# A change to a kernel

A Trainium2 kernel in raw Bass. Each change is traced through the code before it is run; then its result is given, and at the end why.

## The inputs

From the reference program:

~~~python
D_MODEL = 1024
BATCH = 1
SEQ = 512
DEPTH = 2
HEAD_DIM = 64
N_GROUPS = 4
GROUP_WIDTH = D_MODEL // N_GROUPS
D_MIX = N_GROUPS * GROUP_WIDTH
A_Q_HEADS = GROUP_WIDTH // HEAD_DIM
A_KV_HEADS = 2
D_Q_HEADS = GROUP_WIDTH // HEAD_DIM
D_KV_HEADS = 2
B_HEADS = GROUP_WIDTH // HEAD_DIM
C_HEADS = GROUP_WIDTH // HEAD_DIM
CONV_WIDTH = 3
WINDOW = 128
BLOCK = 128
GRID_W = 64
AXIS_DIM = HEAD_DIM // 2
ROPE_THETA = 10000.0
D_FF = 4 * D_MODEL
LN_EPS = 1e-5
RMS_EPS = 1e-6
DN_ALPHA = (2 * DEPTH) ** 0.25
DN_BETA = (8 * DEPTH) ** -0.25
NEG_INF = -1e30
SPLIT_SIZES = (
    A_Q_HEADS * HEAD_DIM, A_KV_HEADS * HEAD_DIM, A_KV_HEADS * HEAD_DIM,
    GROUP_WIDTH, GROUP_WIDTH, GROUP_WIDTH,
    GROUP_WIDTH,
    D_Q_HEADS * HEAD_DIM, D_KV_HEADS * HEAD_DIM, D_KV_HEADS * HEAD_DIM,
)
D_IN_PROJ = 2048
kernel_name = 'hymba_style_hybrid_encoder'
_drawn_inputs = setup_inputs
def setup_inputs(seed: int = 0) -> dict:
    key = jax.random.key(seed)
    ks = jax.random.split(key, 16)
    f32 = jnp.float32
    nrm = lambda k, shape: jax.random.normal(k, shape, dtype=f32)
    return {
        'x': nrm(ks[0], (BATCH, SEQ, D_MODEL)),
        'ln_in_g': 1.0 + 0.02 * nrm(ks[1], (D_MODEL,)),
        'ln_in_b': 0.02 * nrm(ks[2], (D_MODEL,)),
        'w_in': nrm(ks[3], (DEPTH, D_MODEL, D_IN_PROJ)) * D_MODEL ** -0.5,
        'conv_w': nrm(ks[4], (DEPTH, CONV_WIDTH, GROUP_WIDTH)) * CONV_WIDTH ** -0.5,
        'sink': 0.5 * nrm(ks[5], (DEPTH, A_Q_HEADS)),
        'qn_g': 1.0 + 0.02 * nrm(ks[6], (DEPTH, HEAD_DIM)),
        'kn_g': 1.0 + 0.02 * nrm(ks[7], (DEPTH, HEAD_DIM)),
        'grp_g': 1.0 + 0.02 * nrm(ks[8], (DEPTH, D_MIX)),
        'w_out': nrm(ks[9], (DEPTH, D_MIX, D_MODEL)) * (D_MIX ** -0.5) * DN_BETA,
        'ln1_g': 1.0 + 0.02 * nrm(ks[10], (DEPTH, D_MODEL)),
        'ln1_b': 0.02 * nrm(ks[11], (DEPTH, D_MODEL)),
        'w1': nrm(ks[12], (DEPTH, D_MODEL, D_FF)) * (D_MODEL ** -0.5) * DN_BETA,
        'w2': nrm(ks[13], (DEPTH, D_FF, D_MODEL)) * (D_FF ** -0.5) * DN_BETA,
        'ln2_g': 1.0 + 0.02 * nrm(ks[14], (DEPTH, D_MODEL)),
        'ln2_b': 0.02 * nrm(ks[15], (DEPTH, D_MODEL)),
    }
def setup_inputs(seed=0):
    import zlib
    import numpy as np
    out = dict(_drawn_inputs(seed))
    spreads = {}
    factors = {'sink': 8.0, 'qn_g': 8.0, 'kn_g': 8.0, 'grp_g': 5.751}
    for name, (base, spread) in spreads.items():
        noise = np.random.default_rng([zlib.crc32(name.encode()), seed]).standard_normal(out[name].shape)
        drawn = base * np.exp(spread * noise) if base else spread * noise
        out[name] = __import__('jax').numpy.asarray(drawn.astype(out[name].dtype))
    for name, factor in factors.items():
        out[name] = (out[name] * factor).astype(out[name].dtype)
    return out
~~~

## The kernel

This version passes the check below. Parts that the changes do not touch are left out, as marked.

~~~python
import math
from contextlib import ExitStack
import numpy as np
import concourse.bass as bass
from concourse import mybir
F32 = mybir.dt.float32
F32R = mybir.dt.float32r
ALU = mybir.AluOpType
ACT = mybir.ActivationFunctionType
AX_X = mybir.AxisListType.X
P = 128
D_MODEL = 1024
SEQ = 512
DEPTH = 2
HEAD_DIM = 64
GROUP = 256
D_FF = 4 * D_MODEL
# ... lines 18 to 21 left out
LN_EPS = 1e-5
RMS_EPS = 1e-6
ALPHA = (2 * DEPTH) ** 0.25
A_HEADS = 4
TOK = SEQ // P
KT = D_MODEL // P
BANK = 512
BLOCK = 2048
RAW = 2
RING = 4
# ... lines 32 to 35 left out
CHUNKS = D_FF // D_MODEL
CHUNK_BLOCKS = 8
MLP0 = IN_BLOCKS + OUT_BLOCKS
BLOCKS = MLP0 + CHUNKS * CHUNK_BLOCKS
MLP_G0 = 48
HALF_TOK = SEQ // 2
HALF_KT = KT // 2
# ... lines 43 to 49 left out
CHUNK_ADDS = 14
LANDED = (MLP0 // RAW + 2 * CHUNKS, MLP0 // RAW + 3 * CHUNKS)
# ... lines 52 to 54 left out
HALF = SEQ // 2 + 1
COL_CONV, COL_GRP, COL_HEADS, COL_SINK = 0, 6, 10, 14
N_COLS = 18
# ... lines 58 to 64 stand in the diff
    conv_step=8, conv_out=2, group_square=4, square_added=2, square_sum=2,
    mix_hi=12, mix_lo=10, fourier_lo=2, square_mean=10, group_rstd=10,
    qk_turned=6, k_hi=4, k_lo=4, dq_copied=2, dq_hi=4, dq_lo=2, dq_moved=32, freq=2, freq_copied=2, mixed=2, sine_copied=2, folded=2, fourier_step=4, fourier_out=2,
    scores=UNITS, biased=16, row_max=UNITS, neg_max=UNITS, sink_exp=16, probs=UNITS, denom=4,
    inv_denom=8, head_out=8, out_square=8, mix_turned=8, prob_turned=UNITS, prob_copied=UNITS, attended=UNITS,
    added=4 * 8 + CHUNKS * CHUNK_ADDS, relu=32, hidden_square=32, hidden_sum=16 * CHUNKS, hidden_hi=12 * CHUNKS, hidden_lo=12 * CHUNKS,
# ... lines 71 to 75 left out
def unit(u):
    qb, j, kv = (u % 16) // 4, (u // 2) % 2, u % 2
    if u >= 16:
        return True, j, kv, qb, 0, TOK
# ... lines 80 to 85 stand in the diff
    return (step - 3) // 2 if step >= 3 and step % 2 else None
def quad_turned_in(step):
# ... lines 88 to 103 left out
def adds_before(k):
    return kind_before(k, "w")
def last_add(k):
    return max([adds_before(i) + 1 for i in range(k) if SIDE[i][0] == "w" and SIDE[i][2:] == SIDE[k][2:]], default=0)
def build(nc, x_in, w_in, cols_in, rows_in, qk_gain_in, rope_in, dist_in, dft_in, head_dft_in, ident_first_in, out):
    ctx = ExitStack()
    with ctx:
        sems = {}
# ... lines 112 to 116 left out
        def place(name, shape, dt=F32, at=None):
            size = 4 * math.prod(shape[1:])
            offset = top[0] if at is None else at
            t = nc.alloc_sbuf_tensor_at(name, list(shape), dt, offset=offset)
            if at is None:
                top[0] += (size + 31) // 32 * 32
                assert top[0] <= nc.sbuf_usable_end, (name, top[0])
            return t, offset
        x, _ = place("x", [P, TOK, D_MODEL])
        h_hi, at_hi = place("h_hi", [P, KT, SEQ], F32R)
        h_lo, at_lo = place("h_lo", [P, KT, SEQ], F32R)
        mix_hi, _ = place("mix_hi", [P, KT, SEQ], F32R, at=at_hi)
        mix_lo, _ = place("mix_lo", [P, KT, SEQ], F32R, at=at_lo)
        w_raw, _ = place("w_raw", [P, RAW, BLOCK])
        w_hi, _ = place("w_hi", [P, RING, BLOCK], F32R)
        w_lo, _ = place("w_lo", [P, RING, BLOCK], F32R)
        hid_hi, at_hid = place("hid_hi", [P, HALF_KT, 7, HALF_TOK], F32R)
        hid_lo, _ = place("hid_lo", [P, HALF_KT, 7, HALF_TOK], F32R)
# ... lines 135 to 145 left out
        ak_twice, _ = place("ak_twice", [P, TOK, GROUP], at=rest[0])
        dq = share("dq", [P, 2, SEQ])
        dq_lo, _ = place("dq_lo", [P, 2, SEQ], F32R, at=rest[0] - 4 * 2 * SEQ)
        dk_twice, _ = place("dk_twice", [P, TOK, GROUP], at=rest[0])
# ... lines 150 to 153 left out
        bz, _ = place("bz", [P, 2, SEQ], F32, at=at_bz)
        stage = share("stage", [P, STAGES, BANK])
        rest[0] = at_bz + 4 * 2 * SEQ
        head_out, _ = place("head_out", [P, 2, GROUP], F32, at=at_bz + 4 * SEQ)
        at_bo = rest[0]
        bo = share("bo", [P, 2, SEQ])
        dq_even, _ = place("dq_even", [P, 2, SEQ], F32R, at=at_bo)
        dk_hi, _ = place("dk_hi", [P, 2, SEQ], F32R, at=at_hid + 4 * TOK * (GROUP + P))
        co, _ = place("co", [P, 2, SEQ], F32, at=at_lo + 4 * 4 * SEQ)
        ak_hi, _ = place("ak_hi", [P, 2, SEQ], F32R, at=at_hi + 4 * 6 * SEQ)
        ak_lo, _ = place("ak_lo", [P, 2, SEQ], F32R, at=at_lo + 4 * 6 * SEQ)
        sqg, _ = place("sqg", [P, 2, SEQ], F32, at=at_y)
# ... lines 166 to 169 left out
        freq, _ = place("freq", [P, 2, BANK], F32, at=at_sqd)
        head_square, _ = place("head_square", [P, GROUP], F32, at=at_sqd)
        sine, _ = place("sine", [P, 2, SEQ - HALF], F32, at=at_sqd + 4 * 2 * BANK)
        rows, at_rows = place("rows", [P, 2 * D_MODEL])
        aq, _ = place("aq", [P, 2, 2, SEQ], F32R, at=at_rows)
        hid_sum, _ = place("hid_sum", [P, 4, HALF_TOK], F32, at=at_rows)
        qk_gain, _ = place("qk_gain", [P, QK])
        cols, _ = place("cols", [P, N_COLS])
        folded = share("folded", [P, TOK, GROUP])
        dist = share("dist", [P, 3 * P])
        dft, _ = place("dft", [P, TOK // 2, SEQ], F32, at=at_third)
        rope, _ = place("rope", [P, 2, TOK, HEAD_DIM], F32, at=at_third + 4 * (TOK // 2) * SEQ)
        head_dft, _ = place("head_dft", [P, 2, P], F32, at=at_third + 4 * ((TOK // 2) * SEQ + 2 * TOK * HEAD_DIM))
        ident_first, _ = place("ident_first", [P, P + 2 * KT])
        ident, first = ident_first[:, 0:P], ident_first[:, P:P + 2 * KT]
        ones, _ = place("ones", [P, 1])
# ... lines 186 to 194 stand in the diff
        qk_r, _ = place("qk_r", [P, TOK, QK_HEADS])
        mean_sq, _ = place("mean_sq", [P, 4, TOK])
        group_r, _ = place("group_r", [P, 4, TOK])
        mx, _ = place("mx", [P, 2])
        neg_mx, _ = place("neg_mx", [P, 2])
        p_sum, _ = place("p_sum", [P, 2, 4])
        sink_e, _ = place("sink_e", [P, 2, 4])
        den, _ = place("den", [P, 2, 4])
        inv, _ = place("inv", [P, 2, 4])
        head_ss, _ = place("head_ss", [P, 2])
# ... lines 205 to 223 left out
        def wait(eng, l, name, n):
            eng.wait_ge(sems[name], at_(l, name, n))
# ... lines 226 to 282 left out
                        sp.wait_ge(sems["w_lo"], operand(l, c, i + 1))
# ... lines 284 to 307 left out
                    sp.wait_ge(sems["w_lo"], operand(l, CHUNKS - 1, T3 + 1))
                    sp.dma_start(w_raw[:, 1, :], w_in[bass.ds((l + 1) * BLOCKS + 1, 1)].rearrange("a p n -> p (a n)")).then_inc(w_landed[1], 16)
                    sp.wait_ge(sems["w_lo"], operand(l, CHUNKS - 1, B21 + 1))
# ... lines 311 to 313 left out
                    sp.wait_ge(sems["normed"], DEPTH * PER_LAYER["normed"] + 2 * t + half + 1)
# ... lines 315 to 318 left out
        def _(pe):
# ... lines 320 to 364 left out
            with pe.Fori(0, DEPTH) as l:
# ... lines 366 to 463 left out
                def side(k):
                    item = SIDE[k]
                    b = bank[6 + k % 2]
                    if k < 2:
                        wait(pe, l, "k_lo", 2 + k + 1)
                    else:
                        before = SIDE[k - 2][0]
                        if before == "s":
                            wait(pe, l, "square_mean", kind_before(k - 2, "s") + 1)
                        else:
                            wait(pe, l, "added", adds_before(k - 2) + 1)
                    if item[0] == "s":
                        g = item[1]
                        wait(pe, l, "square_added", g + 1)
                        for t in range(TOK):
                            last = pe.matmul(b[:, t:t + 1], sqg[:, 0, t * P:(t + 1) * P], ones[:], start=True, stop=True)
                        last.then_inc(sems["square_sum"], 1)
                    elif item[0] == "w":
                        _, g, t, n = item
                        if (t, n) == (0, 0):
                            block_ready(l, IN_BLOCKS + g)
                        if g == 0:
                            wait(pe, l, "mix_lo", 2)
                        elif g == 1:
                            wait(pe, l, "fourier_lo", 2)
                        else:
                            wait(pe, l, "mix_lo", 2 + 4 * (g - 2) + t + 1)
                        for j in range(2):
                            c = 2 * g + j
                            last = three(b[:], mix_hi[:, c, t * P:(t + 1) * P], mix_lo[:, c, t * P:(t + 1) * P],
                                         *w_cols(IN_BLOCKS + g, j, D_MODEL, n * BANK, BANK), j == 0, j == 1)
                        last.then_inc(sems["products"], 1)
# ... lines 496 to 559 left out
                last_sides = list(sides_of(PAIRS))
# ... lines 561 to 570 left out
                def operand_ready(c, i):
                    pe.wait_ge(sems["w_lo"], operand(l, c, i + 1))
                def hidden_tile(c, m):
                    if m % 2 == 0:
                        operand_ready(c, m // 2)
                    for kt in range(KT):
                        last = hidden(m, kt, 0, TOK, kt == 0, kt == KT - 1)
                    last.then_inc(sems["products"], 1)
# ... lines 579 to 588 left out
                def halves(c, last_chunk):
                    def added(n):
                        pe.wait_ge(sems["added"], l * PER_LAYER["added"] + c * CHUNK_ADDS + (32 + n))
                    def hidden_ready(n):
                        pe.wait_ge(sems["hidden_lo"], l * 12 * CHUNKS + c * 12 + n)
                    operand_ready(c, B11)
                    for t in range(2):
                        pe.wait_ge(sems["relu"], l * 32 + c * KT + (6 + t + 1))
# ... lines 597 to 605 left out
                    for a, b, dst, first, n in ((S2, T2, 6, False, 1), (S4, B22, 4, False, 3), (A12, B21, 2, True, None),
                                                (S3, T3, 6, False, 5), (A22, T4, 6, False, 11)):
                        operand_ready(c, b)
                        for t in range(2):
                            if n is not None:
                                added(n + t)
# ... lines 612 to 615 left out
                                half_product(a, b, dst, t, kt, first)
                def hidden_early(m):
# ... lines 618 to 637 stand in the diff
                def chunk(c, last_chunk):
                    for m in range(8):
                        if m in (2, 6, 7):
                            pe.wait_ge(sems["added"], l * PER_LAYER["added"] + c * CHUNK_ADDS + (32 - CHUNK_ADDS + {2: 10, 6: 13, 7: 14}[m]))
                        hidden_tile(c, m)
                    halves(c, last_chunk)
                with pe.Fori(1, CHUNKS - 1) as c:
                    chunk(c, False)
                chunk(CHUNKS - 1, True)
        @block.scalar
        def _(act):
            act.dma_start(ident_first[:], ident_first_in).then_inc(ident_landed, 16)
            def split_part(l, b, part, raw=None):
                c = slice(part * PART, (part + 1) * PART)
                done = act.copy(w_hi[:, b % RING, c], (w_raw[:, b % RAW, :] if raw is None else raw)[:, c])
                done.then_inc(sems["w_hi" if part == PARTS - 1 else "w_hi_part"], 1)
            def split(l, b, released=None):
                act.wait_ge(w_landed[b % RAW], l * (16 * LANDED[b % RAW]) + 16 * (b // RAW + 1))
                if released is not None:
# ... lines 657 to 668 left out
            def split_in_chunk(l, c, i):
                if i in (T1, T2, T3, T4):
                    act.wait_ge(sems["w_sum"], l * (4 * CHUNKS) + c * 4 + ((T1, T2, T3, T4).index(i) + 1))
                elif i in (B22, B21):
                    act.wait_ge(third_landed, l * (48 * CHUNKS) + c * 48 + (16 if i == B22 else 32))
# ... lines 674 to 679 left out
            def split_of_next_chunk(l, c, i):
                if i == 0:
                    act.wait_ge(third_landed, l * (48 * CHUNKS) + c * 48 + 48)
# ... lines 683 to 703 left out
                act.wait_ge(sems["centred"], 2 + half + 1)
                act.copy(rows[:, half * BANK:(half + 1) * BANK], first_row(0, half)[:]).then_inc(first_kept, 1)
            with act.Fori(0, DEPTH) as l:
# ... lines 707 to 744 left out
                def exponents(u):
# ... lines 746 to 748 left out
                    bias = neg_mx[:, u % 2:u % 2 + 1]
                    wait(act, l, "neg_max", u + 1)
                    if in_d:
                        wait(act, l, "prob_turned", u - STAGES + 1)
                        act.activation(stage[:, u % STAGES, 0:n], bank[u % 2][:, 0:n], ACT.Exp, bias=bias,
                                       scale=HEAD_DIM ** -0.5, accum_out=p_sum[:, quad, i:i + 1]).then_inc(sems["probs"], 1)
                    else:
                        head = head_of(j, kv)
                        act.activation(sink_e[:, quad, i:i + 1], cols[:, COL_SINK + head:COL_SINK + head + 1], ACT.Exp,
                                       bias=bias).then_inc(sems["sink_exp"], 1)
                        act.activation(stage[:, u % STAGES, 0:n], stage[:, u % STAGES, 0:n], ACT.Exp, bias=bias,
                                       accum_out=p_sum[:, quad, i:i + 1]).then_inc(sems["probs"], 1)
# ... lines 761 to 787 left out
                def square_head_out(q):
# ... lines 789 to 791 left out
                    act.activation(head_square[:], head_out[:, q % 2, :], ACT.Square,
                                   accum_out=head_ss[:, q % 2:q % 2 + 1]).then_inc(sems["out_square"], 1)
# ... lines 794 to 811 left out
                def stream_high_tile(t):
                    stream_high(l, 1, t, 0)
                    stream_high(l, 1, t, 1)
                for p in range(PAIRS):
# ... lines 816 to 825 left out
                    if quad_turned_in(p) is not None:
# ... lines 827 to 841 left out
                square_head_out(6)
                for u in pair(PAIRS - 1):
# ... lines 844 to 853 stand in the diff
                        if m >= 2:
                            act.wait_ge(sems["hidden_hi"], l * (12 * CHUNKS) + c * 12 + 3 * (m // 2 - 1) + 2)
                            if m % 2 == 0:
                                act.wait_ge(sems["hidden_sum"], l * (16 * CHUNKS) + c * 16 + 4 * (m // 2))
                            else:
                                act.wait_ge(sems["hidden_lo"], l * (12 * CHUNKS) + c * 12 + 3 * (m // 2 - 1) + 2)
                        act.activation(y[:, m % 2, :], bank[m][:], ACT.Relu, scale=ALPHA ** -0.5).then_inc(sems["relu"], 1)
                        act.wait_ge(sems["relu"], l * 32 + c * KT + (m + 1))
                        act.activation(y[:, m % 2, :], y[:, m % 2, :], ACT.Square).then_inc(sems["hidden_square"], 1)
                        act.wait_ge(sems["hidden_square"], l * 32 + c * KT + (m + 1))
# ... lines 864 to 867 left out
                    def sums(i):
                        act.wait_ge(sems["hidden_sum"], l * (16 * CHUNKS) + c * 16 + 4 * (i + 1))
# ... lines 870 to 886 left out
                        for i in range(2):
                            split_of_next_chunk(l, c, i)
# ... lines 889 to 922 stand in the diff
            dve.memset(half_neg[:], -0.5).then_inc(const_set, 1)
            def split(l, b):
                wait(dve, l, "w_hi", b + 1)
                dve.tensor_tensor(w_lo[:, b % RING, :], w_raw[:, b % RAW, :], w_hi[:, b % RING, :].bitcast(F32),
                                  ALU.subtract).then_inc(sems["w_lo"], 1)
            def split_gained_half(l, b, j):
# ... lines 929 to 932 left out
                c, g = slice(j * D_MODEL, (j + 1) * D_MODEL), gain_column(b, j)
                dve.scalar_tensor_tensor(out=w_lo[:, b % RING, c], in0=w_raw[:, b % RAW, c], scalar=cols[:, g:g + 1],
                                         in1=w_hi[:, b % RING, c].bitcast(F32), op0=ALU.mult, op1=ALU.subtract)\
                   .then_inc(sems["w_lo" if j else "gained_lo"], 1)
            def split_in_chunk(l, c, i):
                dve.wait_ge(sems["w_hi"], operand(l, c, i + 1))
                dve.tensor_tensor(w_lo[:, SLOT[i % CHUNK_OPERANDS], :], raw_of(i),
                                  w_hi[:, SLOT[i % CHUNK_OPERANDS], :].bitcast(F32), ALU.subtract).then_inc(sems["w_lo"], 1)
            def sum_weights(l, c, i):
# ... lines 942 to 944 left out
                if i == T1:
                    dve.wait_ge(sems["w_lo"], operand(l, c, B11 + 1))
                    dve.wait_ge(w_landed[1], l * (16 * LANDED[1]) + c * 48 + 16 * (MLP0 // RAW + 3))
                elif i == T2:
                    dve.wait_ge(sems["w_lo"], operand(l, c, T1 + 1))
                    dve.wait_ge(third_landed, l * (48 * CHUNKS) + c * 48 + 16)
                elif i == T3:
                    dve.wait_ge(sems["w_sum"], l * (4 * CHUNKS) + c * 4 + 2)
                else:
                    dve.wait_ge(sems["w_lo"], operand(l, c, T2 + 1))
                    dve.wait_ge(third_landed, l * (48 * CHUNKS) + c * 48 + 32)
                dve.tensor_tensor(dst, a, b, ALU.subtract).then_inc(sems["w_sum"], 1)
            def split_part(l, b, part):
# ... lines 958 to 964 left out
                dve.tensor_tensor(w_lo[:, b % RING, c], raw[:, c], w_hi[:, b % RING, c].bitcast(F32),
                                  ALU.subtract).then_inc(sems["w_lo" if last else "w_lo_part"], 1)
            def row_stats(t, n):
                dve.bn_stats(bn[:, t, n, :], x[:, t, n * BANK:(n + 1) * BANK]).then_inc(sems["stats"], 1)
            def variance(t, stats_done, moments_done, eps=LN_EPS / ALPHA ** 2):
                counted = dve.to_reg(stats_done)
                dve.wait_ge(x_landed[t] if t else x_half_landed[1], 16)
                dve.wait_ge(sems["stats"], counted)
# ... lines 973 to 990 stand in the diff
                                                 op0=ALU.subtract, op1=ALU.mult).then_inc(sems["centred"], 1)
            def scale(k, t):
                dve.wait_ge(sems["rstd"], 4 * k + (t + 1))
                for half in range(2):
                    dve.wait_ge(sems["centred"], 8 * k + (2 * t + half + 1))
                    c = slice(half * BANK, (half + 1) * BANK)
                    dve.scalar_tensor_tensor(out=x[:, t, c], in0=x[:, t, c], scalar=rstd[:, t:t + 1],
# ... lines 998 to 1004 stand in the diff
            def low_half(l, which, t, half):
                wait(dve, l, "h_hi", 8 * which + 2 * t + half + 1)
                src, dst = turned_half(which, t, half)
                dve.tensor_tensor(h_lo[dst], src, h_hi[dst].bitcast(F32), ALU.subtract).then_inc(sems["h_lo"], 1)
            def stream_low(l, which, t):
                low_half(l, which, t, 0)
                low_half(l, which, t, 1)
            def input_stats(t):
                dve.wait_ge(x_landed[t], 16)
                row_stats(t, 0)
                row_stats(t, 1)
                variance(t, 2 * t + 2, t + 1, LN_EPS)
            def first_norm(t):
                def row(which, half):
# ... lines 1019 to 1022 left out
                    return rows[:, half * BANK:(half + 1) * BANK]
                halves = [slice(half * BANK, (half + 1) * BANK) for half in range(2)]
                dve.wait_ge(sems["moments"], t + 1)
                for half, c in enumerate(halves):
                    dve.scalar_tensor_tensor(out=x[:, t, c], in0=x[:, t, c], scalar=moments[:, t, 0:1], in1=row(0, half),
                                             op0=ALU.subtract, op1=ALU.mult).then_inc(sems["centred"], 1)
                dve.wait_ge(sems["rstd"], t + 1)
                for half, c in enumerate(halves):
                    dve.wait_ge(sems["centred"], 2 * t + half + 1)
                    dve.scalar_tensor_tensor(out=x[:, t, c], in0=x[:, t, c], scalar=rstd[:, t:t + 1], in1=row(1, half),
                                             op0=ALU.mult, op1=ALU.add).then_inc(sems["normed"], 1)
# ... lines 1034 to 1047 left out
            with dve.Fori(0, DEPTH) as l:
# ... lines 1049 to 1131 left out
                def mix_low(g, j, src):
                    c = 2 * g + j
                    wait(dve, l, "mix_hi", c + 1)
                    dve.scalar_tensor_tensor(out=mix_lo[:, c, :], in0=src, scalar=cols[:, COL_GRP + c:COL_GRP + c + 1],
                                             in1=mix_hi[:, c, :].bitcast(F32), op0=ALU.mult, op1=ALU.subtract).then_inc(sems["mix_lo"], 1)
                def mean_square(dst, src, done):
                    dve.tensor_scalar(dst, src, ALPHA ** 2 / GROUP, ALPHA ** 2 * RMS_EPS, ALU.mult, ALU.add).then_inc(sems["square_mean"], 1)
                def scale_quad(q):
# ... lines 1140 to 1142 left out
                    if q < 4:
                        dve.tensor_tensor(den[:, b, :], p_sum[:, b, :], sink_e[:, b, :], ALU.add).then_inc(sems["denom"], 1)
# ... lines 1145 to 1151 left out
                    dve.tensor_tensor(head_out[:, b, :].rearrange("p (h d) -> p h d", h=4),
                                      bank[4 + b][:, 0:GROUP].rearrange("p (h d) -> p h d", h=4),
                                      inv[:, b, :].unsqueeze(2).to_broadcast([P, 4, HEAD_DIM]), ALU.mult).then_inc(sems["head_out"], 1)
# ... lines 1155 to 1163 left out
                def row_maximum(u):
# ... lines 1165 to 1170 left out
                    if not in_d:
# ... lines 1172 to 1175 left out
                        dve.scalar_tensor_tensor(out=stage[:, u % STAGES, 0:n], in0=dist[:, d0:d0 + n], scalar=2.0 ** (-8.0 * (head + 1) / A_HEADS),
                                                 in1=bank[u % 2][:, 0:n], op0=ALU.mult, op1=ALU.add).then_inc(sems["biased"], 1)
# ... lines 1178 to 1180 left out
                        dve.tensor_scalar(neg_mx[:, sl], mx[:, sl], cols[:, COL_SINK + head:COL_SINK + head + 1], -1.0,
                                          ALU.max, ALU.mult).then_inc(sems["neg_max"], 1)
                    else:
                        dve.reduce_max(mx[:, sl], bank[u % 2][:, 0:n], AX_X).then_inc(sems["row_max"], 1)
                        wait(dve, l, "row_max", u + 1)
                        dve.tensor_scalar(neg_mx[:, sl], mx[:, sl], -HEAD_DIM ** -0.5, None, ALU.mult).then_inc(sems["neg_max"], 1)
                row_maximum(0)
# ... lines 1188 to 1194 stand in the diff
                        g = item[1]
                        wait(dve, l, "square_sum", g + 1)
                        mean_square(mean_sq[:, g, :], b[:, 0:TOK], g)
                    elif item[0] == "w":
                        _, g, t, n = item
                        wait(dve, l, "products", 16 + adds_before(k) + 1)
                        if n == 0:
                            wait(dve, l, "group_rstd", g + 1 if g < 2 else 2 + 4 * (g - 2) + t + 1)
                        if last_add(k):
                            wait(dve, l, "added", last_add(k))
                        xs = x[:, t, n * BANK:(n + 1) * BANK]
# ... lines 1206 to 1217 stand in the diff
                       .then_inc(sems["k_lo"], 1)
                side(0)
                for ct in range(2):
# ... lines 1221 to 1223 left out
                    dve.tensor_tensor(o[:, SEQ - 1:HALF - 1:-1], cosine[:, 1:HALF - 1], sine[:, ct, :], ALU.add).then_inc(sems["fourier_step"], 1)
                    dve.tensor_copy(o[:, 0:HALF:HALF - 1], cosine[:, 0:HALF:HALF - 1]).then_inc(sems["fourier_out"], 1)
                for p in range(PAIRS):
                    for u in pair(p):
                        if u >= 2:
                            row_maximum(u)
                        if u % 2 == 0:
                            for k in sides_of(p):
                                if SIDE[k][0] == "s":
                                    side(k)
                    for k in sides_of(p):
                        if SIDE[k][0] == "w":
                            side(k)
                    if quad_turned_in(p) is not None:
                        mix_low_quad(quad_turned_in(p))
                    if quad_scaled_in(p) is not None:
# ... lines 1240 to 1242 left out
                    if p == 14:
                        normalise_first(l, 0)
                normalise_first(l, 1)
                mix_low_quad(6)
                scale_quad(7)
                stream_low(l, 1, 0)
# ... lines 1249 to 1261 stand in the diff
                    a21 = y[:, 0, HALF_TOK:SEQ]
                    def hidden_high(n):
                        dve.wait_ge(sems["hidden_hi"], l * (12 * CHUNKS) + c * 12 + n)
                    def first_quarter(i):
                        hidden_high(3 * i + 1)
                        dve.tensor_tensor(hid_lo[:, i, A11, :], quarter[A11], hid_hi[:, i, A11, :].bitcast(F32), ALU.subtract)\
                           .then_inc(sems["hidden_lo"], 1)
                    def other_quarters(i):
                        def sum_(dst, a, b, op, after):
                            if after is not None:
                                dve.wait_ge(sems["hidden_sum"], l * (16 * CHUNKS) + c * 16 + 4 * i + after)
                            dve.tensor_tensor(hid_sum[:, dst - S1, :], a, b, op).then_inc(sems["hidden_sum"], 1)
                        so_far = {k: hid_sum[:, k - S1, :] for k in (S1, S2)}
                        if i:
                            dve.wait_ge(sems["hidden_lo"], l * (12 * CHUNKS) + c * 12 + 3 * i)
                        dve.wait_ge(sems["hidden_square"], l * 32 + c * KT + 2 * i + 2)
                        sum_(S1, a21, quarter[A22], ALU.add, None)
# ... lines 1279 to 1282 left out
                        dve.tensor_tensor(hid_lo[:, i, A12:A22 + 1, :], y[:, 1, :].rearrange("p (a n) -> p a n", a=2),
                                          hid_hi[:, i, A12:A22 + 1, :].bitcast(F32), ALU.subtract).then_inc(sems["hidden_lo"], 1)
                        hidden_high(3 * i + 3)
                        dve.tensor_tensor(hid_lo[:, i, S1:S4 + 1, :], hid_sum[:], hid_hi[:, i, S1:S4 + 1, :].bitcast(F32),
                                          ALU.subtract).then_inc(sems["hidden_lo"], 1)
                    def add(n):
# ... lines 1289 to 1292 left out
                        dve.wait_ge(sems["added"], l * PER_LAYER["added"] + c * CHUNK_ADDS + (32 if before is None else 32 + before + t + 1))
                        xs = x[:, tile + t, half * BANK:(half + 1) * BANK]
                        dve.tensor_tensor(xs, bank[dst + t][:], xs, ALU.add).then_inc(sems["added"], 1)
                    def stats_of(tile, half, after):
# ... lines 1297 to 1303 stand in the diff
                    low(W2)
                    first_quarter(0)
# ... lines 1306 to 1319 left out
                    add(0)
                    low(B22)
                    add(1)
                    add(2)
                    add(3)
# ... lines 1325 to 1327 left out
                    add(4)
                    add(5)
                    low(T4)
                    add(6)
                    add(7)
                    add(8)
                    add(9)
                    if not last:
                        add(10)
                        low(CHUNK_OPERANDS + W0)
                        add(11)
                        low(CHUNK_OPERANDS + W1)
                        add(12)
# ... lines 1341 to 1352 stand in the diff
                        stream_low(l + 1, 0, 0)
                    add(12)
                    stats_of(3, 1, 11)
# ... lines 1356 to 1363 stand in the diff
                        scale(k, 2)
# ... lines 1365 to 1380 stand in the diff
                chunk(CHUNKS - 1, True)
        @block.gpsimd
        def _(pool):
# ... lines 1384 to 1386 left out
            def load_rows(k):
                pool.wait_ge(sems["normed"], 8 * k)
                pool.dma_start(rows[:], rows_in[bass.ds(k - 1, 1)].to_broadcast([P, 2 * D_MODEL])).then_inc(sems["rows"], 16)
            def power(dst, src, n):
                return pool.tensor_tensor(dst, src, half_neg[:, 0:n], ALU.pow)
            def layer_norm_rstd(k, t0=0, t1=TOK):
                for t in range(t0, t1):
                    pool.wait_ge(sems["var_ready"], 4 * k + (t + 1))
                    power(rstd[:, t:t + 1], var_eps[:, t:t + 1], 1).then_inc(sems["rstd"], 1)
            def split_low(l, b):
                wait(pool, l, "w_hi", b + 1)
                pool.tensor_tensor(w_lo[:, b % RING, :], w_raw[:, b % RAW, :], w_hi[:, b % RING, :].bitcast(F32),
                                   ALU.subtract).then_inc(sems["w_lo"], 1)
            def split_low_part(l, b, part):
# ... lines 1401 to 1406 left out
                pool.tensor_tensor(w_lo[:, b % RING, c], w_raw[:, b % RAW, c], w_hi[:, b % RING, c].bitcast(F32),
                                   ALU.subtract).then_inc(sems["w_lo" if last else "w_lo_part"], 1)
# ... lines 1409 to 1417 left out
            layer_norm_rstd(0, 2, 3)
# ... lines 1419 to 1421 left out
            layer_norm_rstd(0, 3)
            with pool.Fori(0, DEPTH) as l:
# ... lines 1424 to 1426 left out
                for g in range(2):
                    wait(pool, l, "group_square", 2 * g + 2)
                    pool.tensor_tensor(sqg[:, 0, :], sqg[:, 0, :], sqg[:, 1, :], ALU.add).then_inc(sems["square_added"], 1)
# ... lines 1430 to 1433 left out
                                .then_inc(sems["fourier_lo"], 1)
                    wait(pool, l, "square_mean", g + 1)
                    power(group_r[:, g, :], mean_sq[:, g, :], TOK).then_inc(sems["group_rstd"], 1)
                for q in range(8):
                    g, t = q // 4, q % 4
                    if q >= 5:
                        layer_norm_rstd(2 * l + 1, q - 5, q - 4)
                    if q == 0:
                        for j in range(2):
                            wait(pool, l, "dq_hi", 2 * j + 2)
                            pool.tensor_tensor(dq_lo[:, j, :], dq[:, j, :], dq_even[:, j, :].bitcast(F32), ALU.subtract).then_inc(sems["dq_lo"], 1)
# ... lines 1445 to 1450 left out
                    if q == 2:
                        wait(pool, l, "w_lo", 12)
                        split_low(l, 12)
                    if q == 3:
                        load_rows(2 * l + 1)
                    if q == 4:
                        split_low(l, 13)
                layer_norm_rstd(2 * l + 1, TOK - 1)
                load_params(l + 1)
                wait(pool, l, "hidden_lo", 12 * CHUNKS)
                load_rows(2 * l + 2)
                layer_norm_rstd(2 * l + 2)
def lay_out(x, ln_in_g, ln_in_b, w_in, conv_w, sink, qn_g, kn_g, grp_g, w_out, ln1_g, ln1_b, w1, w2, ln2_g, ln2_b):
# ... lines 1464 to 1469 left out
    def columns(name, n, perm=None):
        return order[name] + (np.arange(n) if perm is None else perm)
# ... lines 1472 to 1504 left out
    rows = np.stack([np.concatenate([a[f"{n}_g"][l], a[f"{n}_b"][l]]) for l in range(DEPTH) for n in ("ln1", "ln2")])
# ... lines 1506 to 1544 left out
~~~

## The check

Each version is built for the chip and then run in the instruction-level simulator with its race detector on. The run must end, and the outputs must be finite and agree with the reference within bounds. A version can fail by a data race, a semaphore race, a deadlock, NaN or inf, wrong values, a read of memory that it has not written, or a refusal by the build. The simulator fills memory that was never written with NaN and refuses most reads of bytes that still belong to an earlier tile.

## Change 1, to the kernel above

~~~diff
--- before.py
+++ after.py
@@ -58,7 +58,7 @@
 PER_LAYER = dict(
     w_hi=MLP0 + CHUNKS * CHUNK_OPERANDS, w_lo=MLP0 + CHUNKS * CHUNK_OPERANDS, w_sum=4 * CHUNKS, gained_hi=3, gained_lo=3, w_hi_part=2 * (PARTS - 1), w_lo_part=2 * (PARTS - 1), products=MLP_G0 + CHUNKS * CHUNK_G,
     turned=4 * TOK, h_hi=4 * TOK, h_lo=4 * TOK,
-    stats=10, moments=5, row_sum=3, neg_mean=3, row_square=3, var_ready=8, rstd=8, centred=16, normed=16, rows=32,
+    stats=6, moments=3, row_sum=5, neg_mean=5, row_square=5, var_ready=8, rstd=8, centred=16, normed=16, rows=32,
     param=32,
     qk_gain=TOK, qk_square=TOK, dv_copied=TOK, qk_sum=TOK, qk_eps=TOK, qk_rstd=1, qk_unit=TOK,
     rope_cos=TOK, rope_sin=2 * TOK, qk_roped=2 * TOK, tk_copied=2 * TOK, aq_hi=4, aq_lo=4, bu_copied=2,
@@ -80,6 +80,7 @@
     return False, j, kv, qb, max(0, qb - 1), min(TOK, qb + 2)
 STAGES = 4
 PAIRS = UNITS // 2
+EARLY = 3
 def pair(p):
     return [u for u in (2 * p, 2 * p + 1) if 0 <= u < UNITS]
 def quad_scaled_in(step):
@@ -186,9 +187,9 @@
         half_neg, _ = place("half_neg", [P, TOK * QK_HEADS])
         bn, _ = place("bn", [P, TOK, 2, 6])
         moments, _ = place("moments", [P, TOK, 2])
-        row_sum, _ = place("row_sum", [P, 3])
-        neg_mean, _ = place("neg_mean", [P, 3])
-        row_square, _ = place("row_square", [P, 3])
+        row_sum, _ = place("row_sum", [P, 5])
+        neg_mean, _ = place("neg_mean", [P, 5])
+        row_square, _ = place("row_square", [P, 5])
         var_eps, _ = place("var_eps", [P, TOK])
         rstd, _ = place("rstd", [P, TOK])
         qk_ss, _ = place("qk_ss", [P, TOK, QK_HEADS])
@@ -618,20 +619,20 @@
                     if m % 2 == 0:
                         operand_ready(0, m // 2)
                     for kt in range(KT):
-                        if m == 3 and kt == 2:
+                        if m == EARLY - 1 and kt == KT // 2:
                             turn_stream(3)
                         hidden(m, kt, 0, 2, kt == 0, kt == KT - 1)
                 wait(pe, l, "h_lo", 8 + 4)
                 hidden_early(0)
+                hidden_early(1)
                 turn_stream(2)
-                hidden_early(1)
                 hidden_early(2)
-                hidden_early(3)
                 wait(pe, l, "h_lo", 8 + 8)
-                for m in range(4):
+                for m in range(EARLY):
                     for kt in range(KT):
                         last = hidden(m, kt, 2, 4, kt == 0, kt == KT - 1)
                     last.then_inc(sems["products"], 1)
+                hidden_tile(0, EARLY)
                 for m in range(4, 8):
                     hidden_tile(0, m)
                 halves(0, False)
@@ -844,10 +845,24 @@
                     copy_turned(u)
                 mix_high_quad(6)
                 stream_high_tile(0)
+                def row_moments(i, t, n_added):
+                    junk = y[:].rearrange("p a n -> p (a n)")
+                    if i:
+                        wait(act, l, "row_square", i)
+                    wait(act, l, "added", n_added)
+                    act.activation(junk, x[:, t, :], ACT.Copy, accum_out=row_sum[:, i:i + 1]).then_inc(sems["row_sum"], 1)
+                    wait(act, l, "row_sum", i + 1)
+                    act.activation(neg_mean[:, i:i + 1], row_sum[:, i:i + 1], ACT.Copy, scale=-1.0 / D_MODEL).then_inc(sems["neg_mean"], 1)
+                    wait(act, l, "neg_mean", i + 1)
+                    act.activation(junk, x[:, t, :], ACT.Square, bias=neg_mean[:, i:i + 1], accum_out=row_square[:, i:i + 1])\
+                       .then_inc(sems["row_square"], 1)
                 square_head_out(7)
                 mix_high_quad(7)
-                for t in range(1, TOK):
-                    stream_high_tile(t)
+                stream_high_tile(1)
+                row_moments(0, 2, 30)
+                row_moments(1, 3, 32)
+                stream_high_tile(2)
+                stream_high_tile(3)
                 def chunk(c, last):
                     def squared(m):
                         act.wait_ge(sems["products"], l * PER_LAYER["products"] + c * CHUNK_G + (MLP_G0 + m + 1))
@@ -889,34 +904,25 @@
                 with act.Fori(0, CHUNKS - 1) as c:
                     chunk(c, False)
                 chunk(CHUNKS - 1, True)
-                def row_moments(t):
-                    junk = y[:].rearrange("p a n -> p (a n)")
-                    if t == 0:
-                        wait(act, l, "hidden_lo", 12 * CHUNKS)
-                    else:
-                        wait(act, l, "row_square", t)
-                    wait(act, l, "added", 32 + CHUNK_ADDS * (CHUNKS - 1) + (8, 9, 12)[t] + 1)
-                    act.activation(junk, x[:, t, :], ACT.Copy, accum_out=row_sum[:, t:t + 1]).then_inc(sems["row_sum"], 1)
-                    wait(act, l, "row_sum", t + 1)
-                    act.activation(neg_mean[:, t:t + 1], row_sum[:, t:t + 1], ACT.Copy, scale=-1.0 / D_MODEL).then_inc(sems["neg_mean"], 1)
-                    wait(act, l, "neg_mean", t + 1)
-                    act.activation(junk, x[:, t, :], ACT.Square, bias=neg_mean[:, t:t + 1], accum_out=row_square[:, t:t + 1])\
-                       .then_inc(sems["row_square"], 1)
                 def split_parts(b, raw):
                     wait(act, l + 1, "products", NEXT_RELEASED[b] - CHUNK_G)
                     for part in range(PARTS):
                         split_part(l + 1, b, part, raw)
-                row_moments(0)
+                def second_moments(t):
+                    if t == 0:
+                        wait(act, l, "hidden_lo", 12 * CHUNKS)
+                    row_moments(2 + t, t, 32 + CHUNK_ADDS * (CHUNKS - 1) + (8, 9, 12)[t] + 1)
+                second_moments(0)
                 with act.If(l < DEPTH - 1):
                     act.wait_ge(third_landed, (l + 1) * (48 * CHUNKS))
                     split_parts(0, w_third[:])
-                row_moments(1)
+                second_moments(1)
                 with act.If(l < DEPTH - 1):
                     act.wait_ge(w_landed[1], (l + 1) * (16 * LANDED[1]) + 16)
                     split_parts(1, w_raw[:, 1, :])
                     stream_high(l + 1, 0, 0, 0)
                     stream_high(l + 1, 0, 0, 1)
-                row_moments(2)
+                second_moments(2)
         @block.vector
         def _(dve):
             dve.memset(ones[:], 1.0).then_inc(const_set, 1)
@@ -973,18 +979,18 @@
                 dve.bn_aggr(moments[:, t, :], bn[:, t, :, :].rearrange("p a b -> p (a b)")).then_inc(sems["moments"], 1)
                 dve.wait_ge(sems["moments"], moments_done)
                 dve.tensor_scalar(var_eps[:, t:t + 1], moments[:, t, 1:2], eps, None, ALU.add).then_inc(sems["var_ready"], 1)
-            def variance_of_squares(l, t):
-                wait(dve, l, "row_square", t + 1)
-                dve.tensor_scalar(var_eps[:, t:t + 1], row_square[:, t:t + 1], 1.0 / D_MODEL, LN_EPS / ALPHA ** 2, ALU.mult, ALU.add)\
+            def variance_of_squares(l, i, t):
+                wait(dve, l, "row_square", i + 1)
+                dve.tensor_scalar(var_eps[:, t:t + 1], row_square[:, i:i + 1], 1.0 / D_MODEL, LN_EPS / ALPHA ** 2, ALU.mult, ALU.add)\
                    .then_inc(sems["var_ready"], 1)
-            def centre(k, t, moments_done=None):
+            def centre(k, t, moments_done=None, i=None):
                 if moments_done is not None:
                     dve.wait_ge(sems["moments"], moments_done)
                 dve.wait_ge(sems["rows"], 16 * k)
                 for half in range(2):
                     c = slice(half * BANK, (half + 1) * BANK)
                     if moments_done is None:
-                        dve.scalar_tensor_tensor(out=x[:, t, c], in0=x[:, t, c], scalar=neg_mean[:, t:t + 1], in1=rows[:, c],
+                        dve.scalar_tensor_tensor(out=x[:, t, c], in0=x[:, t, c], scalar=neg_mean[:, i:i + 1], in1=rows[:, c],
                                                  op0=ALU.add, op1=ALU.mult).then_inc(sems["centred"], 1)
                     else:
                         dve.scalar_tensor_tensor(out=x[:, t, c], in0=x[:, t, c], scalar=moments[:, t, 0:1], in1=rows[:, c],
@@ -998,7 +1004,7 @@
                                              in1=rows[:, D_MODEL + half * BANK:D_MODEL + (half + 1) * BANK],
                                              op0=ALU.mult, op1=ALU.add).then_inc(sems["normed"], 1)
             def first_of_layer(l, t):
-                return l * 5 + (4 + t + 1)
+                return l * 3 + (4 + t + 1)
             def normalise_first(l, t):
                 centre(2 * l + 1, t, first_of_layer(l, t))
                 scale(2 * l + 1, t)
@@ -1188,7 +1194,7 @@
                 row_maximum(1)
                 mix_low(0, 0, bo[:, 0, :])
                 mix_low(0, 1, bo[:, 1, :])
-                def side(k, between=None):
+                def side(k):
                     item = SIDE[k]
                     b = bank[6 + k % 2]
                     if item[0] == "s":
@@ -1206,12 +1212,11 @@
                         dve.scalar_tensor_tensor(out=xs, in0=b[:], scalar=group_r[:, g, t:t + 1], in1=xs, op0=ALU.mult, op1=ALU.add)\
                            .then_inc(sems["added"], 1)
                         if g == 3:
-                            if between is not None:
-                                stream_low(l, 1, between)
-                            wait(dve, l, "added", adds_before(k) + 1)
-                            row_stats(t, n)
-                            if n == 1:
-                                variance(t, l * 10 + (8 + 2 * t + 2), first_of_layer(l, t))
+                            if t < 2:
+                                wait(dve, l, "added", adds_before(k) + 1)
+                                row_stats(t, n)
+                                if n == 1:
+                                    variance(t, l * 6 + (8 + 2 * t + 2), first_of_layer(l, t))
                 for kv in range(2):
                     wait(dve, l, "k_hi", 2 + kv + 1)
                     dve.tensor_tensor(dk_lo[:, kv, :], bank[6 + kv][:], dk_hi[:, kv, :].bitcast(F32), ALU.subtract)\
@@ -1249,13 +1254,19 @@
                 last_sides = list(sides_of(PAIRS))
                 side(last_sides[0])
                 mix_low_quad(7)
-                side(last_sides[1], 1)
-                normalise_first(l, 2)
+                side(last_sides[1])
+                stream_low(l, 1, 1)
                 side(last_sides[2])
                 side(last_sides[3])
+                k = 2 * l + 1
+                variance_of_squares(l, 0, 2)
+                centre(k, 2, None, 0)
+                scale(k, 2)
+                variance_of_squares(l, 1, 3)
+                centre(k, 3, None, 1)
+                scale(k, 3)
+                wait(dve, l, "w_lo", 14)
                 stream_low(l, 1, 2)
-                normalise_first(l, 3)
-                wait(dve, l, "w_lo", 14)
                 stream_low(l, 1, 3)
                 def chunk(c, last):
                     quarter = {A11: y[:, 0, 0:HALF_TOK], A12: y[:, 1, 0:HALF_TOK], A22: y[:, 1, HALF_TOK:SEQ]}
@@ -1297,7 +1308,7 @@
                         wait(dve, l, "added", 32 + CHUNK_ADDS * (CHUNKS - 1) + after + 1)
                         row_stats(tile, half)
                     def variance_of_last(t):
-                        variance(t, l * 10 + (16 + 2), l * 5 + (8 + 1))
+                        variance(t, l * 6 + (12 + 2), l * 3 + (6 + 1))
                     def low(*operands):
                         for i in operands:
                             split_in_chunk(l, c, i)
@@ -1341,12 +1352,12 @@
                         add(13)
                         return
                     k = 2 * l + 2
-                    variance_of_squares(l, 0)
-                    centre(k, 0)
+                    variance_of_squares(l, 2, 0)
+                    centre(k, 0, None, 2)
                     scale(k, 0)
                     add(10)
-                    variance_of_squares(l, 1)
-                    centre(k, 1)
+                    variance_of_squares(l, 3, 1)
+                    centre(k, 1, None, 3)
                     add(11)
                     scale(k, 1)
                     with dve.If(l < DEPTH - 1):
@@ -1356,8 +1367,8 @@
                     with dve.If(l < DEPTH - 1):
                         for part in range(PARTS):
                             split_part(l + 1, 0, part)
-                        variance_of_squares(l, 2)
-                        centre(k, 2)
+                        variance_of_squares(l, 4, 2)
+                        centre(k, 2, None, 4)
                         stream_low(l + 1, 0, 1)
                         for part in range(PARTS):
                             split_part(l + 1, 1, part)
@@ -1365,16 +1376,16 @@
                         add(13)
                         stats_of(3, 0, 13)
                         variance_of_last(3)
-                        centre(k, 3, l * 5 + (8 + 1))
+                        centre(k, 3, l * 3 + (6 + 1))
                         stream_low(l + 1, 0, 2)
                     with dve.If(l > DEPTH - 2):
                         add(13)
                         stats_of(3, 0, 13)
-                        variance_of_squares(l, 2)
+                        variance_of_squares(l, 4, 2)
                         variance_of_last(3)
-                        centre(k, 2)
+                        centre(k, 2, None, 4)
                         scale(k, 2)
-                        centre(k, 3, l * 5 + (8 + 1))
+                        centre(k, 3, l * 3 + (6 + 1))
                     scale(k, 3)
                 with dve.Fori(0, CHUNKS - 1) as c:
                     chunk(c, False)
~~~

### Trace

1. The diff, hunk by hunk.
 - `PER_LAYER`: stats 10→6, moments 5→3, row_sum, neg_mean and row_square 3→5.
 - `EARLY = 3`; `row_sum`, `neg_mean` and `row_square` grow to [P, 5].
 - TensorE: `hidden_early` for m = 0, 1, 2 only; `turn_stream(2)` after m = 1; `turn_stream(3)` inside m = 2 at kt = 4; m = 3 becomes `hidden_tile(0, EARLY)`.
 - ScalarE: `row_moments(i, t, n_added)` moves up; calls (0, 2, 30) and (1, 3, 32) stand between `stream_high_tile(1)` and `stream_high_tile(2)`, with scratch in `y`; the layer-end calls become `second_moments`, slots 2 to 4.
 - VectorE: `variance_of_squares` and `centre` take a slot i; stats and variance in `side` run only for t < 2; tiles 2 and 3 use row moments after all four last sides; stats and moments constants change; `wait w_lo 14` moves ahead of `stream_low(l, 1, 2)`.
 - GpSimd: nothing changes.

2. Counters. Do stats and moments still add up? `row_stats` runs for tiles 0 and 1 (4 times) and for `stats_of(3, …)` (2 times), so 6 per layer. The targets are 8+2·0+2 = 10, 12, then `12 + 2` = 14, with 8 from the input norm. Moments: 4+1, 4+2, then 6+1 = 7, so 3 per layer. At l = 1 the bases are 6 and 3. Row slots: 0 and 1 early, 2, 3, 4 late, 5 per layer; `wait row_square i` gives 1, 2, 3, 4 in order. These agree.

3. TensorE reorder. Does m = 3 lose its operand? `hidden_tile(0, 3)` is odd and waits for nothing, but `hidden_early(2)` calls `operand_ready(0, 1)`, which is the block of m = 2 and 3. Products are raised for m = 0, 1, 2, then 3, then 4 to 7, the order `squared(m)` counts. Bank 3 was written earlier in the old order, so its later first write adds no new conflict. The second-half `start` clears the bits of a finished first-half group, which is harmless by the Trainium skill's PSUM page: bits are cleared, not data.

4. Scratch `y`. Who still uses those bytes when `row_moments(0, 2, 30)` writes? `sqg` lies at `at_y`, 2·512·4 = 4096 bytes, the size of `y`. TensorE reads it for `square_sum`; VectorE waits on that before `square_mean`, and the adds that need `group_r` follow, so `added` ≥ 30 comes after those reads. Afterwards `squared(0)` overwrites `y[:, 0, :]`: it waits for `products`, which follows `wait h_lo 8 + 8`, which depends on normalised tile 3, whose variance waited for `row_square` 2. A chain through three engines orders the two writes. Other names possibly at `at_y` are left out.

5. Read and write of `x`. Does 30 mean that tile 2 is complete? In the old order `last_sides[1]` had to raise tile 2's variance before `normalise_first(l, 2)`, so the four items are (3,2,0), (3,2,1), (3,3,0), (3,3,1), and adds number 29 to 32. At 30 tile 2 is done; the two later adds touch tile 3 only. `centre(k, 2, None, 0)` overwrites x after `row_square` ≥ 1, which the Square read raises on completion. Closed by the `row_square` wait. `neg_mean[:, 0:1]` was complete before that Square by `wait neg_mean`. The arithmetic also holds: the sum of squares about the mean, over 1024, plus `LN_EPS / ALPHA ** 2`, matching the `eps` default of `variance`.

6. Order across engines at the tail. The new VectorE order is side[0], `mix_low_quad(7)`, side[1], `stream_low(l, 1, 1)`, side[2], side[3], then `variance_of_squares(l, 0, 2)`. The stream_low waits for h_hi up to 8+2+1+1 = 12, raised by `stream_high_tile(1)`, which stands before the new ScalarE calls, so the new calls do not block it.

 Next question: what does side[2] need? It is (g, t, n) = (3, 3, 0), and with n == 0 it runs `wait(dve, l, "group_rstd", … 2 + 4 * (g - 2) + t + 1)`, that is 2+4+3+1 = 10.

7. Who raises `group_rstd` to 10? `PER_LAYER` gives group_rstd=10. GpSimd raises two in its `for g in range(2)` loop, and the other eight belong to the eight q trips, one per (g, t) = (q // 4, q % 4). The line for them falls in the left-out lines 1445 to 1450; `power` is a GpSimd helper and no other printed line raises the semaphore. The tenth is therefore from q = 7, g = 1, t = 3, inside that trip.

8. What precedes it in q = 7? The trip opens with `if q >= 5: layer_norm_rstd(2 * l + 1, q - 5, q - 4)`. For q = 7 this is tile 2: `pool.wait_ge(sems["var_ready"], 4 * k + (t + 1))`, with l = 0, k = 1, t = 2, so 7. Earlier trips: q = 5 wants 5 (tile 0), q = 6 wants 6 (tile 1).

 Values of `var_ready`: the input norm gives 4, tile 0 in side (3,0,1) gives 5, tile 1 in side (3,1,1) gives 6. In the old code tile 2 in side (3,2,1) gave 7 before side[2] began, since `variance(t, …)` ran for every t. The new `if t < 2:` removes that. The seventh now comes from `variance_of_squares(l, 0, 2)`, which VectorE reaches only after side[2] and side[3].

9. Can the ring open anywhere? GpSimd stands at `var_ready` ≥ 7 with 6, so `group_rstd` stays at 9. VectorE stands in side[2] at `group_rstd` ≥ 10, so `variance_of_squares(l, 0, 2)` is never issued. ScalarE may finish `row_moments(0, 2, 30)` and raise `row_square` to 1, then stops at `added` ≥ 32 with 30; `row_square` alone raises no `var_ready`. The Trainium skill's PSUM page describes the GpSimd and VectorE queues as strict FIFO, so neither instruction passes the wait in front of it. TensorE can do nothing for either semaphore. The ring depends on no timing and closes in the first layer.

10. Other places. The move of `wait w_lo 14`: GpSimd runs `split_low(l, 13)` at q = 4, before any rstd of this norm, so that wait would be met. The layer-end slots `variance_of_squares(l, 2, 0)` to `(l, 4, 2)` match `row_moments(2 + t, …)`.

11. Weighing. Counters, scratch bytes, x ordering and arithmetic close. The one fault is the circular wait: tile 2's variance now follows an add that needs the last group rstd, while GpSimd computes that rstd only after tile 2's variance. The unseen group_rstd line would have to stand outside the q = 7 trip to avoid it, which the printed structure does not allow. The forecast is a stop in layer 0, on every schedule.

Verdict before the run: it deadlocks (chance of passing: 4 in 100).

### Result

The version deadlocked.

~~~text
DeadlockException: Deadlock detected!
simulate(): machine quiescent with 16 timeline(s) still parked — deadlock:
  Core 0: DVE waits for PL, PL waits for DVE.
  The program has branches, so an instruction said to be still to come may never run.
  Core 0: DVE is stuck at I-5852 (RegisterAlu, just before kernel.py:1212): group_rstd (Sem162) is 9 and must be >= 10. PL I-6705 (TensorTensor, kernel.py:1402) adds 1 on each pass of its loop, and PL is stuck in that loop at I-6797; 9 more instructions would add to it.
  Core 0: PL is stuck at I-6797 (TensorTensor, kernel.py:1402): var_ready (Sem133) is 6 and must be >= 7. DVE I-5687 (TensorScalarPtr, kernel.py:981) a
~~~

## Trying a fix

Steps 7 and 8 found it: group_rstd at 9, wanting 10, is VectorE's wait in side[2]; var_ready at 6, wanting 7, is GpSimd's in trip q = 7. The repair moves tile 2's rstd past the loop, leaving VectorE's new order intact.

~~~diff
--- before.py
+++ after.py
@@ -1448,5 +1448,5 @@
                 for q in range(8):
                     g, t = q // 4, q % 4
-                    if q >= 5:
+                    if q in (5, 6):
                         layer_norm_rstd(2 * l + 1, q - 5, q - 4)
                     if q == 0:
@@ -1467,5 +1467,5 @@
                     if q == 4:
                         split_low(l, 13)
-                layer_norm_rstd(2 * l + 1, TOK - 1)
+                layer_norm_rstd(2 * l + 1, TOK - 2)
                 load_params(l + 1)
                 wait(pool, l, "hidden_lo", 12 * CHUNKS)
~~~

Trip q = 7 can now raise group_rstd to 10 without tile 2's variance, so VectorE finishes the adds. After the loop GpSimd serves tiles 2 and 3 in var_ready order; rstd still totals four for this norm. No count or space changes. The remaining risk is a race or another wait that the deadlock hid, likely in the bytes of y or the moved transposes, whose lines are partly left out. Chance of passing: 80 in 100.

The patched version passed the check.

The pass confirms that tile 2's rstd can follow the q loop and that the check finds no second fault behind the ring; it proves nothing on a chip, where the patched version was not run. The patch cures the fault: the two hunks belong together, and neither was tested alone. It keeps the whole change and adds no order that the change did not already force, since VectorE issues tile 2's variance only after side[2], whose add needs the tenth `group_rstd`.

## Why change 1 failed

The rule is that an engine's in-order stream must not put a wait ahead of work that the awaited engine needs before it can satisfy that wait. It comes from the code's order of waits, with the Trainium skill's PSUM page on strict FIFO queues. Before the change, `variance(t, …)` ran for tile 2 inside `side(last_sides[1])`, ahead of the add that needs the last group rstd. A chip would hang too (not run).

The trace in hindsight. The forecast before the run was right. Step 8 decided it, and step 9 closed the ring.

Step 7 rested on left-out lines for the place of the q = 7 `group_rstd` increment. The message settles that: GpSimd is parked at tile 2's wait with the increment still missing, so it lies behind that wait.

The patched version keeps the diff's counters, `y` scratch and x ordering that steps 2, 4 and 5 closed; its pass supports them under the simulator. Other names at `at_y` remain unseen.

To carry over. When a change moves a producer later on one engine, follow the other engine's in-order stream from the wait that it meets, and check that nothing behind that wait is needed before the producer's new place.
